# A change to a kernel

A Trainium2 kernel in Tile for eight cores. Each change is traced through the code before it is run; then its result is given, and at the end why.

## The inputs

From the reference program:

~~~python
D_MODEL = 1024
BATCH = 1
SEQ = 1024
DEPTH = 1
HEAD_DIM = 64
N_HEADS_A = 8
N_HEADS_B = 8
N_KV_B = 2
GQA_GROUP = N_HEADS_B // N_KV_B
D_A = N_HEADS_A * HEAD_DIM
D_B = N_HEADS_B * HEAD_DIM
D_KV_B = N_KV_B * HEAD_DIM
D_MIX = D_A + D_B
SPLITS = (D_A, 2 * D_A, 3 * D_A, 4 * D_A, 4 * D_A + D_B, 4 * D_A + D_B + D_KV_B, 4 * D_A + D_B + 2 * D_KV_B)
D_IN = 4 * D_A + 2 * D_B + 2 * D_KV_B
DIL_PATTERNS = ((128, 1), (512, 4), (2048, 16))
BLOCK = 128
GRID_W = 64
ROPE_THETA = 10000.0
N_BUCKETS = 32
MAX_DISTANCE = 1024
PLE_DIM = 256
EPS = 1e-6
NEG_INF = -1e30
kernel_name = "hybrid_dilated_gqa2drope_encoder_layer"
_drawn_inputs = setup_float32
def setup_float32(seed: int = 0) -> dict:
    key = jax.random.key(0)
    ks = jax.random.split(key, 13)
    f32 = jnp.float32
    x = jax.random.normal(ks[0], (BATCH, SEQ, D_MODEL), f32)
    p = jax.random.normal(ks[1], (DEPTH, BATCH, SEQ, PLE_DIM), f32)
    ln_g = 1.0 + 0.02 * jax.random.normal(ks[2], (DEPTH, D_MODEL), f32)
    w_in = jax.random.normal(ks[3], (DEPTH, D_MODEL, D_IN), f32) * D_MODEL ** -0.5
    qn_a = 1.0 + 0.02 * jax.random.normal(ks[4], (DEPTH, HEAD_DIM), f32)
    kn_a = 1.0 + 0.02 * jax.random.normal(ks[5], (DEPTH, HEAD_DIM), f32)
    qn_b = 1.0 + 0.02 * jax.random.normal(ks[6], (DEPTH, HEAD_DIM), f32)
    kn_b = 1.0 + 0.02 * jax.random.normal(ks[7], (DEPTH, HEAD_DIM), f32)
    w_out = jax.random.normal(ks[8], (DEPTH, D_MIX, D_MODEL), f32) * D_MIX ** -0.5
    w_ple = jax.random.normal(ks[9], (DEPTH, PLE_DIM, D_MODEL), f32) * PLE_DIM ** -0.5
    w_pgate = jax.random.normal(ks[10], (DEPTH, D_MODEL, D_MODEL), f32) * D_MODEL ** -0.5
    rel_bias = 0.5 * jax.random.normal(ks[11], (N_BUCKETS, N_HEADS_A), f32)
    return {"x": x, "p": p, "ln_g": ln_g, "w_in": w_in, "qn_a": qn_a, "kn_a": kn_a,
            "qn_b": qn_b, "kn_b": kn_b, "w_out": w_out, "w_ple": w_ple,
            "w_pgate": w_pgate, "rel_bias": rel_bias}
def setup_float32(seed=0):
    import zlib
    import numpy as np
    out = dict(_drawn_inputs(seed))
    spreads = {}
    factors = {'ln_g': 8.0,
     'qn_a': 8.0,
     'kn_a': 8.0,
     'qn_b': 8.0,
     'kn_b': 8.0,
     'rel_bias': 2.916,
     'p': 3.567,
     'w_ple': 3.582,
     'w_pgate': 5.101}
    for name, (base, spread) in spreads.items():
        noise = np.random.default_rng([zlib.crc32(name.encode()), seed]).standard_normal(out[name].shape)
        drawn = base * np.exp(spread * noise) if base else spread * noise
        out[name] = __import__('jax').numpy.asarray(drawn.astype(out[name].dtype))
    for name, factor in factors.items():
        out[name] = (out[name] * factor).astype(out[name].dtype)
    return out
def setup_inputs():
    return {k: jnp.asarray(v).astype(jnp.bfloat16) for k, v in setup_float32(0).items()}
~~~

## The kernel

This version passes the check below.

~~~python
import math
import numpy as np
from concourse import mybir, bass
from concourse.kernels.custom_comms.mesh import tile_mesh_alltoall_device, tile_mesh_allgather_device
F = mybir.ActivationFunctionType
A = mybir.AluOpType
X = mybir.AxisListType
ET = mybir.EngineType
BF = mybir.dt.bfloat16
FH = mybir.dt.float16
F32 = mybir.dt.float32
CORES = ("core_a", "core_b", "hbm")
EPS = 1e-6
MASK = -60000.0
GROUPS = [list(range(8))]
def input_shard_spec():
    return {"rel_bias": (None, CORES)}
def _bucket(rel):
    n = np.abs(rel)
    nf = np.maximum(n, 8).astype(np.float32)
    large = 8 + (np.log(nf / np.float32(8)) / np.float32(math.log(1024 / 8)) * np.float32(8)).astype(np.int32)
    large = np.minimum(large, 15)
    return np.where(rel > 0, 16, 0) + np.where(n < 8, n, large)
def _bias_const():
    o = np.zeros((33, 4, 512), np.float32)
    i = np.arange(512) - 255
    for s in range(4):
        d = i if s < 2 else -i
        if s % 2 == 0:
            c = (np.abs(d) <= 64).astype(int)
        else:
            c = (np.abs(d) <= 64).astype(int) + (d % 4 == 0)
            d = 4 * d
        o[_bucket(d), s, np.arange(512)] = 1.0
        o[32, s] = np.where(c > 0, np.log(np.maximum(c, 1)), MASK)
    return o.reshape(33, 2048).astype(np.float16)
def _rope_const():
    n = 16
    inv = (10000.0 ** (-np.arange(n, dtype=np.float32) / n)).astype(np.float32)
    t = np.arange(1024)
    ang = np.concatenate([(t // 64)[:, None] * inv, (t % 64)[:, None] * inv], -1).astype(np.float32)
    out = np.stack([np.cos(ang), np.sin(ang)], 1)
    return out.reshape(8, 128, 2, 32).transpose(1, 2, 0, 3).reshape(128, 512).astype(np.float16)
def kernel(tc, ins, outs):
    nc = tc.nc
    pid = nc.sync.partition_id()
    pidv = nc.vector.partition_id()
    x = ins["x"][0]
    w = ins["w_in"][0]
    V, S, G, T = nc.vector, nc.scalar, nc.gpsimd, nc.tensor
    eye = np.eye(128, dtype=np.float32)
    ident_c = nc.inline_tensor(np.concatenate([eye, eye[::-1]], 1).astype(np.float16), name="ident_c")
    rope_c = nc.inline_tensor(_rope_const(), name="rope_c")
    bias_c = nc.inline_tensor(_bias_const(), name="bias_c")
    bvec_d = nc.dram_tensor("bvec_d", [4, 512], FH)
    v_d = nc.dram_tensor("v_d", [1024, 65], FH)
    with tc.sbuf_pool(name="cst", bufs=1) as cst, tc.sbuf_pool(name="wk", bufs=2) as wk, \
            tc.psum_pool(name="pA", bufs=3) as pA, tc.psum_pool(name="pS", bufs=2) as pS, \
            tc.manual_schedule(engines={ET.PE, ET.Activation, ET.DVE, ET.SP}):
        def big():
            return pA.tile([128, 1024], F32, name="a")
        idj = cst.tile([128, 256], FH, name="idj")
        ident, anti = idj[:, 0:128], idj[:, 128:256]
        gl = cst.tile([8, 128], BF, name="gl")
        xT = cst.tile([128, 8, 1024], BF, name="xT")
        wraw = cst.tile([128, 8, 8, 64], BF, name="wraw")
        wv = w.rearrange("(k p) n -> p k n", p=128)
        def load_w(eng, c, js, me):
            mq = me // 4
            offs = [me * 64, me * 64 + 2048, me * 64 + 512, mq * 64 + 2560,
                    me * 64 + 1024, me * 64 + 1536, mq * 64 + 2688, me * 64 + 2816]
            ks = slice(4 * c, 4 * c + 4)
            for j in js:
                eng.dma_start(out=wraw[:, ks, j, :], in_=wv[:, ks, bass.ds(offs[j], 64)])
        G.dma_start(out=gl[:], in_=ins["ln_g"][0].rearrange("(k p) -> k p", p=128))
        rbb = cst.tile([32, 1], BF, name="rbb")
        G.dma_start(out=rbb[:], in_=ins["rel_bias"][:, :])
        ms_, mg_ = nc.scalar.partition_id(), nc.gpsimd.partition_id()
        S.dma_start(out=idj[:], in_=ident_c[:])
        bias_s = cst.tile([33, 2048], FH, name="bias_s")
        S.dma_start(out=bias_s[:], in_=bias_c[:])
        rope = cst.tile([128, 2, 8, 32], FH, name="rope")
        gbc = cst.tile([128, 2, 64], BF, name="gbc")
        ga2 = cst.tile([64, 2], BF, name="ga2")
        load_w(nc.sync, 0, range(3), pid)
        load_w(S, 0, range(3, 6), ms_)
        load_w(G, 0, range(6, 8), mg_)
        for k in range(8):
            nc.sync.dma_start_transpose(out=xT[:, k, :], in_=x[:, k * 128:(k + 1) * 128])
        for c in range(2):
            if c == 1:
                load_w(S, c, range(4), ms_)
                load_w(G, c, range(4, 8), mg_)
            else:
                G.dma_start(out=gbc[:, 0, :], in_=ins["qn_b"][0:1, :].broadcast_to([128, 64]))
                G.dma_start(out=gbc[:, 1, :], in_=ins["kn_b"][0:1, :].broadcast_to([128, 64]))
                G.dma_start(out=rope[:].rearrange("p a b c -> p (a b c)"), in_=rope_c[:])
        G.dma_start(out=ga2[:, 0:1], in_=ins["qn_a"][0:1, :].rearrange("a d -> d a"))
        G.dma_start(out=ga2[:, 1:2], in_=ins["kn_a"][0:1, :].rearrange("a d -> d a"))
        dum = cst.tile([1, 2], F32, name="dum")
        wz = cst.tile([128, 512], BF, name="wz")
        V.memset(wz[:], 0.0)
        V.memset(dum[:], 1.0)
        S.activation(dum[:, 0:1], dum[:, 0:1], F.Sqrt)
        ones = cst.tile([128, 1], BF, name="ones")
        V.memset(ones[:], 1.0)
        rb = cst.tile([33, 1], FH, name="rb")
        V.memset(rb[:], 1.0)
        warm0 = big()
        def heat(n, warm=None):
            warm = warm if warm is not None else warm0
            for _ in range(n):
                T.matmul(warm[:, 0:512], wz[:, 0:128], wz[:], start=True, stop=True)
        heat(7)
        V.tensor_copy(rb[0:32, :], rbb[:])
        identb = cst.tile([128, 128], BF, name="identb")
        V.tensor_copy(identb[:], ident)
        lg = cst.tile([128, 8], F32, name="lg")
        lgp = pS.tile([128, 8], BF, name="s")
        T.transpose(lgp[:], gl[:], identb[0:8, 0:8])
        V.tensor_copy(lg[:], lgp[:])
        brow = cst.tile([1, 2048], FH, name="brow")
        heat(3)
        for j in range(2):
            bp = big()
            for h in range(2):
                T.matmul(bp[0:1, h * 512:(h + 1) * 512], rb[:], bias_s[:, j * 1024 + h * 512:j * 1024 + (h + 1) * 512], start=True, stop=True)
            V.tensor_copy(brow[:, j * 1024:(j + 1) * 1024], bp[0:1, :])
        heat(16)
        nc.sync.dma_start(out=bvec_d[:].rearrange("a b -> (a b)").unsqueeze(0), in_=brow[:])
        strips = cst.tile([128, 4, 384], FH, name="strips")
        bsrc = bvec_d[0:1, 0:384]
        nc.sync.dma_start(out=strips[:], in_=bass.AP(bsrc.tensor, bsrc.offset, [[1, 128], [512, 4], [1, 384]]))
        gsc = cst.tile([128, 2, 64], F32, name="gsc")
        G.tensor_scalar(gsc[:, 0, :], gbc[:, 0, :], 0.125, None, A.mult)
        G.tensor_copy(gsc[:, 1, :], gbc[:, 1, :])
        gsw = cst.tile([128, 2, 64], F32, name="gsw")
        gv = gsc[:].rearrange("p a (b c) -> p (a b) c", c=2)
        gw = gsw[:].rearrange("p a (b c) -> p (a b) c", c=2)
        G.tensor_scalar(gw[:, :, 0:1], gv[:, :, 1:2], -1.0, None, A.mult)
        G.tensor_copy(gw[:, :, 1:2], gv[:, :, 0:1])
        RC = cst.tile([128, 8, 2, 64], FH, name="RC")
        RS = cst.tile([128, 8, 2, 64], FH, name="RS")
        for j in range(2):
            for c in range(2):
                for dst, tb, gg in ((RC, 0, gsc), (RS, 1, gsw)):
                    d = dst[:, :, j, :].rearrange("p t (d c) -> p t d c", c=2)[:, :, :, c]
                    g1 = gg[:, j:j + 1, :].rearrange("p o (d c) -> p o d c", c=2)[:, :, :, c]
                    G.tensor_tensor(d, rope[:, tb], g1.broadcast_to([128, 8, 32]), A.mult)
        qA = cst.tile([128, 1024], FH, name="qA")
        kA = cst.tile([128, 1024], FH, name="kA")
        qB = cst.tile([128, 1024], FH, name="qB")
        kB = cst.tile([128, 1024], FH, name="kB")
        vg = cst.tile([128, 8, 2, 130], FH, name="vg")
        wt = cst.tile([128, 8, 512], FH, name="wt")
        epx = cst.tile([128, 4, 2], F32, name="epx")
        rx = cst.tile([128, 8], F32, name="rx")
        rt = cst.tile([128, 4, 8], F32, name="rt")
        ssq = cst.tile([128, 8, 4], F32, name="ssq")
        qk = cst.tile([128, 8, 4, 64], FH, name="qk")
        gA = cst.tile([64, 1], F32, name="gA")
        pj = [None] * 8
        bigs = []
        for t in range(3):
            b = big()
            bigs.append(b[:])
            pj[2 * t], pj[2 * t + 1] = b[:, 0:512], b[:, 512:1024]
        def proj(i, k):
            T.matmul(pj[i], xT[:, k, i * 128:(i + 1) * 128], wt[:, k, :], start=(k == 0), stop=(k == 7))
        mp = pS.tile([128, 8], F32, name="s")
        p6 = pS.tile([128, 512], F32, name="s")
        pj[6] = p6[:]
        for k in range(8):
            V.tensor_scalar(wt[:, k, :], wraw[:, k].rearrange("p a b -> p (a b)"), lg[:, k:k + 1], None, A.mult)
            sqx = wk.tile([128, 1024], BF, name="sqx")
            S.activation(sqx[:], xT[:, k, :], F.Square)
            for i in range(4):
                proj(i, k)
            for i in range(8):
                T.matmul(mp[:, i:i + 1], sqx[:, i * 128:(i + 1) * 128], ones[:], start=(k == 0 and i == 0), stop=(k == 7), skip_group_check=True)
        for t in (qA, kA):
            V.memset(t[64:128, :], 0.0)
        for t in (qB, kB):
            V.memset(t[0:64, :], 0.0)
        V.memset(kA[64:65, :], 1.0)
        V.memset(kB[0:1, :], 1.0)
        V.memset(vg[:, :, :, 64:65], 2.0)
        V.scalar_tensor_tensor(gA[:], ga2[:, 0:1], 0.125, ga2[:, 1:2], A.mult, A.mult)
        V.tensor_scalar(rx[:], mp[:], 1.0 / 1024, EPS, A.mult, A.add)
        V.tensor_scalar(epx[:].rearrange("p t u -> p (t u)"), rx[:], EPS, None, A.mult)
        def s1(t):
            sq = wk.tile([128, 2, 256], F32, name="sq")
            if t < 3:
                S.activation(sq[:], bigs[t].rearrange("p (u c) -> p u c", u=2)[:, :, 0:256], F.Square)
            else:
                for u in range(2):
                    S.activation(sq[:, u, :], pj[6 + u][:, 0:256], F.Square)
            return sq
        def s2(t, sq):
            V.tensor_reduce(ssq[:, 2 * t:2 * t + 2, :], sq[:].rearrange("p u (h d) -> p u h d", d=64), X.X, A.add)
        def eps_sqrt(a, b):
            V.scalar_tensor_tensor(rt[:, a:b, :].rearrange("p t (u h) -> p (t u) h", u=2), ssq[:, 2 * a:2 * b, :], 1.0 / 64,
                                   epx[:, a:b, :].rearrange("p t u -> p (t u)").unsqueeze(2).broadcast_to([128, 2 * (b - a), 4]), A.mult, A.add)
            S.activation(rt[:, a:b, :], rt[:, a:b, :], F.Sqrt)
            V.reciprocal(rt[:, a:b, :], rt[:, a:b, :])
        def s3(t):
            sl = slice(2 * t, 2 * t + 2)
            fac = rt[:, t, :].rearrange("p (u h) -> p u h", u=2).unsqueeze(3).broadcast_to([128, 2, 4, 64])
            if t < 3:
                V.tensor_tensor(qk[:, sl], bigs[t].rearrange("p (u c) -> p u c", u=2)[:, :, 0:256].rearrange("p u (h d) -> p u h d", d=64), fac, A.mult)
            else:
                for u in range(2):
                    V.tensor_tensor(qk[:, 6 + u], pj[6 + u][:, 0:256].rearrange("p (h d) -> p h d", d=64), fac[:, u], A.mult)
            qb = qk[:, sl].rearrange("p u (j b) d -> p (u j) b d", b=2)[:, :, 1, :]
            qbc = qb.rearrange("p a (d c) -> p a d c", c=2)
            t1 = wk.tile([128, 4, 64], FH, name="t1")
            t2 = wk.tile([128, 4, 64], FH, name="t2")
            rc = RC[:, sl].rearrange("p u j d -> p (u j) d")
            rs = RS[:, sl].rearrange("p u j (d c) -> p (u j) d c", c=2)
            G.tensor_tensor(t1[:], qb, rc, A.mult)
            for c in range(2):
                G.tensor_tensor(t2[:].rearrange("p a (d c) -> p a d c", c=2)[:, :, :, c], qbc[:, :, :, 1 - c], rs[:, :, :, c], A.mult)
            G.tensor_tensor(qb, t1[:], t2[:], A.add)
        def vcopy(t):
            for i in (2 * t, 2 * t + 1):
                S.activation(vg[:, i].rearrange("p b (j d) -> p (b j) d", d=65)[:, :, 0:64],
                             pj[i][:, 256:512].rearrange("p (b d) -> p b d", d=64), F.Copy, scale=rx[:, i:i + 1])
        def s4a(pool, t0, n, keng):
            tp = pool.tile([64, 2, 256 * n], FH, name="a" if pool is pA else "s")
            for j in range(2):
                for u in range(2 * n):
                    T.transpose(tp[:, j, u * 128:(u + 1) * 128], qk[:, 2 * t0 + u, 2 * j, :], ident)
            cs = slice(t0 * 256, (t0 + n) * 256)
            V.tensor_scalar(qA[0:64, cs], tp[:, 0, :], gA[:], None, A.mult)
            if keng is S:
                S.copy(kA[0:64, cs], tp[:, 1, :])
            else:
                V.tensor_copy(kA[0:64, cs], tp[:, 1, :])
        def s4b(t):
            tp = pS.tile([128, 2, 256], FH, name="s")
            for j in range(2):
                for u in range(2):
                    T.transpose(tp[:, j, u * 128:(u + 1) * 128], qk[:, 2 * t + u, 2 * j:2 * j + 2].rearrange("p b d -> p (b d)"), ident)
            cs = slice(t * 256, (t + 1) * 256)
            S.copy(qB[64:128, cs], tp[64:128, 0, :])
            S.copy(kB[64:128, cs], tp[64:128, 1, :])
        def tail(i):
            for k in range(8):
                proj(i, k)
        S.activation(rx[:], rx[:], F.Sqrt)
        sq0 = s1(0)
        sq1 = s1(1)
        tail(4)
        tail(5)
        s2(0, sq0)
        V.reciprocal(rx[:], rx[:])
        s2(1, sq1)
        eps_sqrt(0, 2)
        vcopy(0)
        s3(0)
        s3(1)
        vcopy(1)
        tail(6)
        s4a(pA, 0, 2, S)
        p7 = pS.tile([128, 512], F32, name="s")
        pj[7] = p7[:]
        tail(7)
        sq2 = s1(2)
        s2(2, sq2)
        eps_sqrt(2, 3)
        s3(2)
        s4a(pA, 2, 1, V)
        sq3 = s1(3)
        vcopy(2)
        s2(3, sq3)
        eps_sqrt(3, 4)
        s3(3)
        vcopy(3)
        S.activation(dum[:, 1:2], dum[:, 1:2], F.Exp)
        heat(10, big())
        s4a(pA, 3, 1, V)
        wo = cst.tile([128, 8, 1024], BF, name="wo")
        nc.sync.dma_start(out=wo[0:64], in_=ins["w_out"][0, 0:512].rearrange("(k p) n -> p k n", p=64))
        nc.sync.dma_start(out=wo[64:128], in_=ins["w_out"][0, 512:1024].rearrange("(k p) n -> p k n", p=64))
        nc.sync.dma_start(out=v_d[:].rearrange("(i p) c -> p i c", p=128), in_=vg[:, :, 0, 0:65])
        vcl = cst.tile([128, 2, 4, 65], FH, name="vcl")
        nc.sync.dma_start(out=vcl[:].rearrange("p g r c -> p g (r c)"), in_=v_d[:].rearrange("(g p r) c -> p g (r c)", g=2, r=4))
        wp = cst.tile([128, 2, 1024], BF, name="wp")
        nc.sync.dma_start(out=wp[:], in_=ins["w_ple"][0].rearrange("(k p) n -> p k n", p=128))
        pr = cst.tile([128, 256], BF, name="pr")
        for h in range(2):
            nc.sync.dma_start(out=pr[h * 64:(h + 1) * 64, :], in_=ins["p"][0, 0, bass.ds(pid * 64 + h * 512, 64), :])
        wg = cst.tile([128, 8, 1024], BF, name="wg")
        nc.sync.dma_start(out=wg[:], in_=ins["w_pgate"][0].rearrange("(k p) n -> p k n", p=128))
        sg = cst.tile([128, 8, 2, 64], FH, name="sg")
        mA = cst.tile([128, 2, 8], FH, name="mA")
        mB = cst.tile([128, 8], FH, name="mB")
        m1n = cst.tile([1, 1024], F32, name="m1n")
        y = cst.tile([128, 8, 2, 64], BF, name="y")
        yT = cst.tile([128, 8, 128], BF, name="yT")
        rden = cst.tile([128, 2, 8], F32, name="rden")
        PA = cst.tile([128, 2, 8, 256], FH, name="PA")
        accs = cst.tile([65, 1024], BF, name="accs")
        def window(i):
            return min(max(128 * i - 64, 0), 768)
        def units(pat, g):
            out = []
            for n in range(4):
                i = 4 * g + n
                if pat == 0:
                    s = window(i)
                    out.append((slice(128 * i, 128 * i + 128), slice(s, s + 256), s - 128 * i + 128))
                else:
                    r, h = i // 2, i % 2
                    out.append((slice(r + 512 * h, r + 512 * h + 509, 4), slice(r, r + 1021, 4), 128 - 128 * h))
            return out
        def band(pat, g, rev, lhs, rhs, kk):
            sp = big()
            us = units(pat, g)
            for b in range(2):
                x0, x1 = us[2 * b][2], us[2 * b + 1][2]
                st = strips[:, 2 * rev + pat, x0:x0 + 256]
                st = bass.AP(st.tensor, st.offset, [list(st.ap[0]), [x1 - x0, 2], [1, 256]])
                T.matmul(sp[:, b * 512:(b + 1) * 512], anti, st, start=True, stop=False, skip_group_check=True)
                for n in (2 * b, 2 * b + 1):
                    T.matmul(sp[:, n * 256:(n + 1) * 256], lhs[0:kk, us[n][0]], rhs[0:kk, us[n][1]], start=False,
                             stop=(n % 2 == 1), skip_group_check=True)
            return sp
        def a_p1(pat, g):
            sp = band(pat, g, 0, qA, kA, 64)
            V.tensor_reduce(mA[:, pat, 4 * g:4 * g + 4], sp[:].rearrange("p (a b) -> p a b", a=4), X.X, A.max)
        def a_p2(pat, g):
            sp = band(pat, g, 1, kA, qA, 128)
            S.activation(PA[:, pat, 4 * g:4 * g + 4, :].rearrange("p a b -> p (a b)"), sp[:], F.Exp)
        def m_row(dst, cols):
            for n in range(cols.shape[1]):
                T.matmul(dst[:, n * 128:(n + 1) * 128], cols[:, n:n + 1], ident, start=True, stop=True)
        def b_p1(i):
            sp = big()
            for h in range(2):
                T.matmul(sp[:, h * 512:(h + 1) * 512], qB[64:128, i * 128:(i + 1) * 128], kB[64:128, h * 512:(h + 1) * 512], start=True, stop=True)
            V.tensor_reduce(mB[:, i:i + 1], sp[:], X.X, A.max)
        def b_row(h):
            mp = pS.tile([1, 512], F32, name="s")
            m_row(mp, mB[:, 4 * h:4 * h + 4])
            S.mul(qB[0:1, h * 512:(h + 1) * 512], mp[:], -1.0)
        def b_p2(h, P, jj):
            sp = big()
            for u in range(2):
                j = 2 * jj + u
                T.matmul(sp[:, u * 512:(u + 1) * 512], kB[:, j * 128:(j + 1) * 128], qB[:, h * 512:(h + 1) * 512], start=True, stop=True)
            S.activation(P[:, 2 * jj:2 * jj + 2, :].rearrange("p a b -> p (a b)"), sp[:], F.Exp)
        def finish(b, h, po):
            r4 = rden[:, b, 4 * h:4 * h + 4]
            V.reciprocal(r4, po[:, :, 64:65].rearrange("p a b -> p (a b)"))
            for n in range(4):
                i = 4 * h + n
                V.scalar_tensor_tensor(y[:, i, b, :], po[:, n, 0:64], rden[:, b, i:i + 1], sg[:, i, b, :], A.mult, A.mult)
        def b_pv(h, P):
            po = pS.tile([128, 4, 65], F32, name="s")
            for n in range(4):
                for j in range(8):
                    T.matmul(po[:, n, :], P[:, j, n * 128:(n + 1) * 128], vg[:, j, 1, 0:65], start=(j == 0), stop=(j == 7))
            finish(1, h, po)
        def a_pv():
            acc = big()
            started = set()
            def mm(c0, c1, step, lhsT, rhs):
                bank = c0 // 512
                T.matmul(acc[0:65, c0:c1:step], lhsT, rhs, start=(bank not in started), stop=True, skip_group_check=True)
                started.add(bank)
            for i in range(8):
                r, g = i // 2, i % 2
                for b in range(2):
                    mm(512 * b + r, 512 * b + r + 509, 4, vcl[:, g, r, :], PA[:, 1, i, b * 128:(b + 1) * 128])
            for j in range(8):
                s = window(j)
                cuts = [s] + [c for c in (512,) if s < c < s + 256] + [s + 256]
                for c0, c1 in zip(cuts, cuts[1:]):
                    mm(c0, c1, 1, vg[:, j, 0, 0:65], PA[:, 0, j, c0 - s:c1 - s])
            V.tensor_copy(accs[:, 0:512], acc[0:65, 0:512])
            S.copy(accs[:, 512:1024], acc[0:65, 512:1024])
        def a_fin(h):
            po = pS.tile([128, 4, 66], BF, name="s")
            for n in range(4):
                i = 4 * h + n
                T.transpose(po[:, n, 0:65], accs[:, i * 128:(i + 1) * 128], identb[0:65, 0:65])
            finish(0, h, po)
        def y_t(h):
            yp = pS.tile([128, 4, 128], BF, name="s")
            for n in range(4):
                T.transpose(yp[:, n, :], y[:, 4 * h + n].rearrange("p a b -> p (a b)"), identb[:])
            V.tensor_copy(yT[:, 4 * h:4 * h + 4, :], yp[:])
        yr = [cst.tile([128, 8, 64], BF, name=f"yr{h}") for h in range(2)]
        og = [cst.tile([64, 8, 1024], BF, name=f"og{h}") for h in range(2)]
        for h in range(2):
            V.tensor_copy(yr[h][:, 0, 0:4], rx[:, 0:4])
            V.tensor_copy(og[h][:, 0, 0:4], rx[0:64, 0:4])
        a_p1(0, 0)
        a_p1(0, 1)
        a_p1(1, 0)
        s4b(0)
        s4b(1)
        a_p1(1, 1)
        mp1 = big()
        m_row(mp1[0:1, :], mA[:, 0, :])
        S.mul(m1n[:], mp1[0:1, :], -1.0)
        s4b(2)
        s4b(3)
        b_p1(0)
        mp23 = big()
        m_row(mp23[0:1, :], mA[:, 1, :])
        V.scalar_tensor_tensor(qA[64:65, :].rearrange("a (p r) -> a r p", r=4), mp23[0:1, :].rearrange("a (r p) -> a r p", r=4), -1.0,
                               m1n[:].rearrange("a (p r) -> a r p", r=4), A.mult, A.min)
        b_p1(1)
        b_p1(2)
        a_p2(0, 0)
        a_p2(0, 1)
        b_p1(3)
        a_p2(1, 0)
        a_p2(1, 1)
        b_row(0)
        gview = vg[:, :, :, 65:129].rearrange("p a b c -> p (a b) c")
        sgv = sg[:].rearrange("p a b c -> p (a b) c")
        S.activation(sgv, gview, F.Tanh, scale=0.5)
        G.tensor_scalar(sgv, sgv, 1.0, None, A.add)
        G.tensor_tensor(sgv, sgv, gview, A.mult)
        PB = [wk.tile([128, 8, 512], FH, name="PB") for _ in range(2)]
        b_p1(4)
        b_p2(0, PB[0], 0)
        a_pv()
        b_p2(0, PB[0], 1)
        b_p1(5)
        a_fin(0)
        b_p2(0, PB[0], 2)
        b_p1(6)
        b_p2(0, PB[0], 3)
        a_fin(1)
        b_p1(7)
        b_pv(0, PB[0])
        y_t(0)
        b_row(1)
        for jj in range(4):
            b_p2(1, PB[1], jj)
        pT = cst.tile([128, 2, 128], BF, name="pT")
        pp = pS.tile([128, 2, 128], BF, name="s")
        for k in range(2):
            T.transpose(pp[:, k, :], pr[:, k * 128:(k + 1) * 128], identb[:])
        V.tensor_copy(pT[:], pp[:])
        ple = cst.tile([128, 8, 128], F32, name="ple")
        pl = big()
        for m in range(8):
            for k in range(2):
                T.matmul(pl[:, m * 128:(m + 1) * 128], wp[:, k, m * 128:(m + 1) * 128], pT[:, k, :], start=(k == 0), stop=(k == 1))
        V.tensor_scalar(ple[:].rearrange("p a b -> p (a b)"), pl[:], 0.5, None, A.mult)
        def a2a(h):
            tile_mesh_alltoall_device(tc, yr[h][:], yT[:, 4 * h:4 * h + 4, :].rearrange("p a b -> p (a b)").rearrange("p (s f) -> p s f", s=8),
                                      replica_groups=GROUPS)
        def x1(h):
            xo = pS.tile([128, 8, 64], F32, name="s")
            for m in range(8):
                for r in range(8):
                    T.matmul(xo[:, m, :], wo[:, r, m * 128:(m + 1) * 128], yr[h][:, r, :], start=(r == 0), stop=(r == 7))
            x1b = wk.tile([128, 8, 64], BF, name="x1b")
            V.tensor_tensor(x1b[:], xo[:], xT[:, :, bass.ds(pidv * 64 + h * 512, 64)], A.add)
            return x1b
        def gate(h, x1b):
            gp = pS.tile([128, 8, 64], F32, name="s")
            for m in range(8):
                for k in range(8):
                    T.matmul(gp[:, m, :], wg[:, k, m * 128:(m + 1) * 128], x1b[:, k, :], start=(k == 0), stop=(k == 7))
            th = wk.tile([128, 8, 64], F32, name="th")
            S.activation(th[:], gp[:], F.Tanh, scale=0.5)
            o = wk.tile([128, 8, 64], BF, name="o")
            V.scalar_tensor_tensor(o[:], th[:], 1.0, ple[:, :, h * 64:(h + 1) * 64], A.add, A.mult)
            return o
        def final(h, x1b, o):
            op = big()
            for m in range(8):
                T.matmul(op[0:64, m * 128:(m + 1) * 128], x1b[:, m, :], identb[:], start=True, stop=False)
                T.matmul(op[0:64, m * 128:(m + 1) * 128], o[:, m, :], identb[:], start=False, stop=True)
            ob = wk.tile([64, 1024], BF, name="ob")
            S.copy(ob[:, 0:512], op[0:64, 0:512])
            V.tensor_copy(ob[:, 512:1024], op[0:64, 512:1024])
            tile_mesh_allgather_device(tc, og[h][:], ob[:], "R p f -> S p R f", replica_groups=GROUPS)
            nc.sync.dma_start(out=outs[0][0, h * 512:(h + 1) * 512].rearrange("(r p) f -> p r f", p=64), in_=og[h][:])
        a2a(0)
        xb0 = x1(0)
        b_pv(1, PB[1])
        y_t(1)
        a2a(1)
        o0 = gate(0, xb0)
        final(0, xb0, o0)
        xb1 = x1(1)
        o1 = gate(1, xb1)
        final(1, xb1, o1)
~~~

## The check

Each version is built for the chip and then run in the instruction-level simulator with its race detector on. The run must end, and the outputs must be finite and agree with the reference within bounds. A version can fail by a data race, a semaphore race, a deadlock, NaN or inf, wrong values, a read of memory that it has not written, or a refusal by the build. The simulator fills memory that was never written with NaN and refuses most reads of bytes that still belong to an earlier tile. Tile gives a tile its slot at its first write; tiles of one tag take their slots in the order in which the code first writes them, while other ready work may be reordered; a deadlock over slots is found when the kernel is built.

## Change 1, to the kernel above

~~~diff
--- before.py
+++ after.py
@@ -190,14 +190,14 @@
         V.tensor_scalar(epx[:].rearrange("p t u -> p (t u)"), rx[:], EPS, None, A.mult)
         def s1(t):
             sq = wk.tile([128, 2, 256], F32, name="sq")
-            if t < 3:
-                S.activation(sq[:], bigs[t].rearrange("p (u c) -> p u c", u=2)[:, :, 0:256], F.Square)
-            else:
-                for u in range(2):
-                    S.activation(sq[:, u, :], pj[6 + u][:, 0:256], F.Square)
+            S.activation(sq[:], bigs[t].rearrange("p (u c) -> p u c", u=2)[:, :, 0:256], F.Square)
             return sq
         def s2(t, sq):
             V.tensor_reduce(ssq[:, 2 * t:2 * t + 2, :], sq[:].rearrange("p u (h d) -> p u h d", d=64), X.X, A.add)
+        def s12(i):
+            sq = wk.tile([128, 2, 256], F32, name="sq")
+            S.activation(sq[:, 0, :], pj[i][:, 0:256], F.Square)
+            return lambda: V.tensor_reduce(ssq[:, i, :], sq[:, 0, :].rearrange("p (h d) -> p h d", d=64), X.X, A.add)
         def eps_sqrt(a, b):
             V.scalar_tensor_tensor(rt[:, a:b, :].rearrange("p t (u h) -> p (t u) h", u=2), ssq[:, 2 * a:2 * b, :], 1.0 / 64,
                                    epx[:, a:b, :].rearrange("p t u -> p (t u)").unsqueeze(2).broadcast_to([128, 2 * (b - a), 4]), A.mult, A.add)
@@ -259,26 +259,24 @@
         vcopy(0)
         s3(0)
         s3(1)
+        sq2 = s1(2)
         vcopy(1)
+        s2(2, sq2)
+        eps_sqrt(2, 3)
+        s3(2)
         tail(6)
         s4a(pA, 0, 2, S)
+        r6 = s12(6)
+        vcopy(2)
         p7 = pS.tile([128, 512], F32, name="s")
         pj[7] = p7[:]
         tail(7)
-        sq2 = s1(2)
-        s2(2, sq2)
-        eps_sqrt(2, 3)
-        s3(2)
-        s4a(pA, 2, 1, V)
-        sq3 = s1(3)
-        vcopy(2)
-        s2(3, sq3)
+        r6()
+        s4a(pA, 2, 1, S)
+        r7 = s12(7)
+        r7()
         eps_sqrt(3, 4)
         s3(3)
-        vcopy(3)
-        S.activation(dum[:, 1:2], dum[:, 1:2], F.Exp)
-        heat(10, big())
-        s4a(pA, 3, 1, V)
         wo = cst.tile([128, 8, 1024], BF, name="wo")
         nc.sync.dma_start(out=wo[0:64], in_=ins["w_out"][0, 0:512].rearrange("(k p) n -> p k n", p=64))
         nc.sync.dma_start(out=wo[64:128], in_=ins["w_out"][0, 512:1024].rearrange("(k p) n -> p k n", p=64))
@@ -327,7 +325,7 @@
                              stop=(n % 2 == 1), skip_group_check=True)
             return sp
         def a_p1(pat, g):
-            sp = band(pat, g, 0, qA, kA, 64)
+            sp = band(pat, g, 0, qA, kA, 128)
             V.tensor_reduce(mA[:, pat, 4 * g:4 * g + 4], sp[:].rearrange("p (a b) -> p a b", a=4), X.X, A.max)
         def a_p2(pat, g):
             sp = band(pat, g, 1, kA, qA, 128)
@@ -338,7 +336,7 @@
         def b_p1(i):
             sp = big()
             for h in range(2):
-                T.matmul(sp[:, h * 512:(h + 1) * 512], qB[64:128, i * 128:(i + 1) * 128], kB[64:128, h * 512:(h + 1) * 512], start=True, stop=True)
+                T.matmul(sp[:, h * 512:(h + 1) * 512], qB[:, i * 128:(i + 1) * 128], kB[:, h * 512:(h + 1) * 512], start=True, stop=True)
             V.tensor_reduce(mB[:, i:i + 1], sp[:], X.X, A.max)
         def b_row(h):
             mp = pS.tile([1, 512], F32, name="s")
@@ -397,6 +395,13 @@
             V.tensor_copy(yr[h][:, 0, 0:4], rx[:, 0:4])
             V.tensor_copy(og[h][:, 0, 0:4], rx[0:64, 0:4])
         a_p1(0, 0)
+        s4a(pA, 3, 1, S)
+        vcopy(3)
+        gview = vg[:, :, :, 65:129].rearrange("p a b c -> p (a b) c")
+        sgv = sg[:].rearrange("p a b c -> p (a b) c")
+        S.activation(sgv, gview, F.Tanh, scale=0.5)
+        G.tensor_scalar(sgv, sgv, 1.0, None, A.add)
+        G.tensor_tensor(sgv, sgv, gview, A.mult)
         a_p1(0, 1)
         a_p1(1, 0)
         s4b(0)
@@ -404,9 +409,9 @@
         a_p1(1, 1)
         mp1 = big()
         m_row(mp1[0:1, :], mA[:, 0, :])
-        S.mul(m1n[:], mp1[0:1, :], -1.0)
         s4b(2)
         s4b(3)
+        S.mul(m1n[:], mp1[0:1, :], -1.0)
         b_p1(0)
         mp23 = big()
         m_row(mp23[0:1, :], mA[:, 1, :])
@@ -415,33 +420,30 @@
         b_p1(1)
         b_p1(2)
         a_p2(0, 0)
+        b_p1(3)
         a_p2(0, 1)
-        b_p1(3)
         a_p2(1, 0)
+        b_p1(4)
+        b_row(0)
         a_p2(1, 1)
-        b_row(0)
-        gview = vg[:, :, :, 65:129].rearrange("p a b c -> p (a b) c")
-        sgv = sg[:].rearrange("p a b c -> p (a b) c")
-        S.activation(sgv, gview, F.Tanh, scale=0.5)
-        G.tensor_scalar(sgv, sgv, 1.0, None, A.add)
-        G.tensor_tensor(sgv, sgv, gview, A.mult)
         PB = [wk.tile([128, 8, 512], FH, name="PB") for _ in range(2)]
-        b_p1(4)
+        b_p1(5)
         b_p2(0, PB[0], 0)
+        b_p1(6)
+        b_p2(0, PB[0], 1)
+        b_p1(7)
         a_pv()
-        b_p2(0, PB[0], 1)
-        b_p1(5)
+        b_p2(0, PB[0], 2)
+        b_p2(0, PB[0], 3)
+        b_row(1)
         a_fin(0)
-        b_p2(0, PB[0], 2)
-        b_p1(6)
-        b_p2(0, PB[0], 3)
         a_fin(1)
-        b_p1(7)
+        b_p2(1, PB[1], 0)
         b_pv(0, PB[0])
+        b_p2(1, PB[1], 1)
+        b_p2(1, PB[1], 2)
         y_t(0)
-        b_row(1)
-        for jj in range(4):
-            b_p2(1, PB[1], jj)
+        b_p2(1, PB[1], 3)
         pT = cst.tile([128, 2, 128], BF, name="pT")
         pp = pS.tile([128, 2, 128], BF, name="s")
         for k in range(2):
~~~

### Trace

Step 1. The hunks in order.
- H1: `s1` loses its `t >= 3` branch. `s12(i)` is added: a `wk` tile, tag `sq` (2 slots), half written, and a delayed reduce into `ssq[:, i, :]`.
- H2: `s1(2)`, `s2(2)`, `eps_sqrt(2, 3)`, `s3(2)` and `vcopy(2)` move earlier; `s12(6)` and `s12(7)` replace `s1(3)`/`s2(3)`. `vcopy(3)`, the dummy Exp, `heat(10, big())` and `s4a(pA, 3, 1, V)` leave the place before `wo`.
- H3: `a_p1` contracts 128 rows of `qA`/`kA` instead of 64.
- H4: `b_p1` contracts 128 rows of `qB`/`kB` instead of 64:128.
- H5: `s4a(pA, 3, 1, S)`, `vcopy(3)` and the `sg` work now follow `a_p1(0, 0)`.
- H6: `S.mul(m1n...)` goes after `s4b(3)`.
- H7: `b_p1`, `a_p2`, `b_row`, `b_p2`, `a_pv`, `a_fin` are reordered; tags `a` (3 slots) and `s` (2 slots).

Step 2. H1: does `s12` read an unwritten half of its tile? `S.activation(sq[:, 0, :], ...)` writes half 0, and the lambda reads `sq[:, 0, :]` only. Shape 256 splits as 4 heads of 64, and `ssq[:, i, :]` is [128, 4]. `ssq` rows 6 and 7 are both written before `eps_sqrt(3, 4)` reads `ssq[:, 6:8, :]`, because `r6()` and `r7()` stand above it. Slots of `sq`: sq0, sq1, sq2, r6, r7. r7 needs the slot of sq2, whose reader `s2(2, sq2)` is long past. No cycle.

Step 3. H2, PSUM slots. The three `bigs` fill tag `a`. The tile of `s4a(pA, 0, 2, S)` needs one back: `bigs[0]` has readers `s1(0)`, `s3(0)`, `vcopy(0)`, all earlier on their queues. `s4a(pA, 2, 1, S)` can take that of `bigs[1]`, whose readers `s1(1)`, `s3(1)`, `vcopy(1)` are earlier too. In tag `s` the order is `lgp`, `mp`, `p6`, `p7`. `p7` needs `mp`, last read by `V.tensor_scalar(rx[:], mp[:], ...)`. All four queues can advance.

Step 4. H2, operands. `s1(2)` needs `pj[4]` and `pj[5]`; `tail(4)` and `tail(5)` come before. `s3(2)` needs `rt[:, 2]`, written by `eps_sqrt(2, 3)` just above. `vcopy(2)` needs `rx` after `V.reciprocal(rx[:], rx[:])`, also above. These reads are covered.

Step 5. H2, the removed `vcopy(3)`. Which bytes did it write, and who reads them? With t=3, i is 6 then 7, and it writes `vg[:, i]` viewed as `"p b (j d) -> p (b j) d"`, d=65, columns 0:64. That is `vg[:, 6:8, :, 0:64]` and `vg[:, 6:8, :, 65:129]`. The other writers of `vg` are `vcopy(0..2)` for i=0..5 and `V.memset(vg[:, :, :, 64:65], 2.0)` for the single column 64.

The first reader after `s3(3)` is unchanged text below `wo`: `nc.sync.dma_start(out=v_d[:].rearrange("(i p) c -> p i c", p=128), in_=vg[:, :, 0, 0:65])`. It covers all i from 0 to 7. Formerly `vcopy(3)` stood above it. Now the call stands after `a_p1(0, 0)`, which comes after this DMA, after the `vcl`, `wp`, `pr`, `wg` loads, and after the function definitions.

Step 6. Can scheduling put `vcopy(3)` ahead of that DMA? Dependencies come from the order in which the code traces accesses. The DMA is traced as a read first, so the later ScalarE write of `vg[:, 6:8]` is a write after read and must wait for it. The engines involved, `ET.Activation` and `ET.SP`, are also in `manual_schedule`. The order is therefore fixed the wrong way, without a race: the DMA reads `vg[:, 6, 0, 0:64]` and `vg[:, 7, 0, 0:64]` before any instruction has written them. `vg` is a `cst` tile of its own name with one slot, taken at the memset, so no earlier writer of the tile supplies those bytes.

Step 7. Is the value used? `v_d` rows 768 to 1023 receive the unwritten bytes. `vcl` reads `"(g p r) c -> p g (r c)"` with g=2, r=4: t = 512g + 4p + r, so g=1, p=64..127 for every r holds them. In `a_pv`, `vcl[:, g, r, :]` is the stationary operand for i=1, 3, 5, 7, over all 128 partitions. The NaN fill would then spread to `acc`, `accs`, `y` and the output. The stale-read fault comes first, at the DMA itself.

Step 8. H3: do rows 64:128 change the first-pass scores? `qA` rows 64:128 are memset to 0 and `kA` rows 64:128 to 0 with row 64 at 1. Row 64 of `qA` is rewritten only by the `scalar_tensor_tensor` after `mp23`, which follows all four `a_p1` calls. The extra products are 0·1 and 0·0, so scores are unchanged.

Step 9. H5: `a_p1(0, 0)` runs before the last `s4a`. It uses units i=0..3: queries 0 to 511, keys up to 575, where the last window, `window(3)` = 320, ends. `s4a(pA, 0, 2, S)` covers 0:512 and `s4a(pA, 2, 1, S)` covers 512:768. Columns 768 and up are first read by `a_p1(0, 1)`, below the moved `s4a`. Closed by that order.

Step 10. H4 and H7: `b_p1` now reads `qB` row 0. `b_row(0)` writes columns 0:512 after `b_p1(3)`; `b_p1(4)` to `b_p1(7)` read columns from 512, still zero there. `b_row(1)` follows `b_p1(7)`. Rows 1:64 of both operands are zero from the memset. Scores keep their value.

Step 11. H6 and H7, slots. `mp1` stays held through `s4b(2)`, `s4b(3)`, whose tiles are in tag `s` and whose copies sit ahead of `S.mul(m1n...)` on ScalarE; their transposes need nothing from it. `acc` is released by a VectorE and a ScalarE copy that stand before the `b_p2(0, PB[0], 2)` exponent. `b_p2(1, PB[1], 0)` follows `b_row(1)`. No cycle appears. The moved Tanh reads `vg` after `vcopy(3)`, and `sg` is complete in order before `finish`.

Step 12. Weighing. The reordering, the wider contractions and the slots hold. The store of `vg[:, :, 0, 0:65]` to `v_d` precedes the only writer of its blocks 6 and 7 on every schedule. The forecast is failure by a read of never-written memory at that DMA; if the simulator lets the copy pass, the same fault would show as NaN downstream, which is ranked second.

Verdict before the run: it reads memory that it has not written, or goes out of bounds (chance of passing: 3 in 100).

### Result

The version read memory that it had not written, or went out of bounds.

~~~text
concourse.bass_interp.WorkerFailure: Worker process crashed during simulation: 1 (exit code 1), 2 (exit code 1), 3 (exit code 1), 4 (exit code 1), 5 (exit code 1), 6 (exit code 1), 7 (exit code 1), 8 (exit code 1)
Worker 1 raised RuntimeError: Attempt to read data for sbuf tensor vg_233 (id: 31) accessed memory that's partially uninitialized
(The other workers' errors are in this exception's `raised`, and on stderr.)
~~~

## Trying a fix

Steps 5 to 7 found this fault. The tensor `vg_233` in the message from worker 1 is `vg`; "partially uninitialized" fits blocks 6 and 7. The store and its `vcl` reload move below `vcopy(3)`, keeping that call after `a_p1(0, 0)` as the change placed it.

~~~diff
--- before.py
+++ after.py
@@ -281,7 +281,4 @@
         nc.sync.dma_start(out=wo[0:64], in_=ins["w_out"][0, 0:512].rearrange("(k p) n -> p k n", p=64))
         nc.sync.dma_start(out=wo[64:128], in_=ins["w_out"][0, 512:1024].rearrange("(k p) n -> p k n", p=64))
-        nc.sync.dma_start(out=v_d[:].rearrange("(i p) c -> p i c", p=128), in_=vg[:, :, 0, 0:65])
-        vcl = cst.tile([128, 2, 4, 65], FH, name="vcl")
-        nc.sync.dma_start(out=vcl[:].rearrange("p g r c -> p g (r c)"), in_=v_d[:].rearrange("(g p r) c -> p g (r c)", g=2, r=4))
         wp = cst.tile([128, 2, 1024], BF, name="wp")
         nc.sync.dma_start(out=wp[:], in_=ins["w_ple"][0].rearrange("(k p) n -> p k n", p=128))
@@ -398,4 +395,7 @@
         s4a(pA, 3, 1, S)
         vcopy(3)
+        nc.sync.dma_start(out=v_d[:].rearrange("(i p) c -> p i c", p=128), in_=vg[:, :, 0, 0:65])
+        vcl = cst.tile([128, 2, 4, 65], FH, name="vcl")
+        nc.sync.dma_start(out=vcl[:].rearrange("p g r c -> p g (r c)"), in_=v_d[:].rearrange("(g p r) c -> p g (r c)", g=2, r=4))
         gview = vg[:, :, :, 65:129].rearrange("p a b c -> p (a b) c")
         sgv = sg[:].rearrange("p a b c -> p (a b) c")
~~~

All eight blocks of `vg` are written before the store, and `vcl` is loaded before `a_pv`, its only reader. The SP queue now issues `wo`, `wp`, `pr` and `wg` first; none waits on `vg`. No tile or byte is added. The remaining risk is a fault in the reordered second half that the early stop hid; the slot orders of tags `a` and `s` show no cycle, so passing is likely. Chance of passing: 90 in 100.

The patched version passed the check.

The pass confirms that the late `vcopy(3)` can stay once the store and reload follow it; the patched version was not run on a chip. The patch cures the fault and takes back no part of the change. It gives up the early place of both `v_d` DMAs on the SP queue, now behind the `wp`, `pr` and `wg` loads. Returning `vcopy(3)` to a place above the store would also mend it, at the cost of that move.

## Why change 1 failed

The deciding rule is Tile's: dependencies follow the order in which the code traces the accesses. A write traced after a read waits for that read, and the read gets no wait for the values that the write will bring. Before the change, `vcopy(3)` stood above the store, which therefore depended on all four copies.

On a chip, rows 768 to 1023 of `v_d` would hold stale SBUF bytes, and `a_pv` would use them through `vcl`: wrong output (not run).

The trace in hindsight. The forecast was right. Steps 5 and 6 decided it, and they hold: they listed the writers of `vg` for i = 6 and 7 and noted that the DMA is traced before the moved `vcopy(3)`. Two wordings were loose: step 7 speaks of a stale read where the message reports unwritten memory, and step 12 calls `vcopy(3)` the only writer of blocks 6 and 7, although the memset of step 5 had written their column 64.

The result settles the read of unwritten `vg`. The build accepted the version, so it found no deadlock over slots, which agrees with the slot checks of steps 2, 3 and 11. The failing run did not test the operand and zero-row checks of steps 4 and 8 to 10 in full; the patched version, which keeps those lines and passes, supports them in the simulator. Step 12 named no second fault beyond NaN spreading from the same bytes, and the patched version showed none.

To carry over. When a call that writes any part of a tile is moved later, list every reader of those bytes between the old and new places, DMAs included; Tile orders by the written order and will make the late write wait for the early read.
